# A change to a kernel

A Trainium2 kernel in raw Bass. Each change is traced through the code before it is run; then its result is given, and at the end why.

## The inputs

From the reference program:

~~~python
D_MODEL = 1024
BATCH = 1
SEQ = 256
DEPTH = 1
GRID_W = 64
CTX_LEN = 256
HEAD_DIM = 64
RWKV_WIDTH = D_MODEL
RWKV_HEADS = RWKV_WIDTH // HEAD_DIM
DECAY_LORA = 64
ICLR_LORA = 64
GATE_LORA = 128
GN_EPS = 64e-5
NORM_EPS = 1e-12
CONV_WIDTH = D_MODEL
CONV_GROUPS = CONV_WIDTH // HEAD_DIM
CONV_K = 3
N_EXPERTS = 32
TOP_K = 4
D_FF = D_MODEL
SWIGLU_LIMIT = 7.0
SWIGLU_ALPHA = 1.702
MOE_BLOCK = 256
RMS_EPS = 1e-6
K_OFF = 0
V_OFF = K_OFF + RWKV_WIDTH
DECAY_OFF = V_OFF + RWKV_WIDTH
ICLR_OFF = DECAY_OFF + 2 * DECAY_LORA
STATE_COLS = ICLR_OFF + 2 * ICLR_LORA
R_OFF = STATE_COLS
GLORA_OFF = R_OFF + RWKV_WIDTH
SHIFT_COLS = GLORA_OFF + GATE_LORA
CONV_OFF = SHIFT_COLS
GATE_OFF = CONV_OFF + 3 * CONV_WIDTH
N_IN = GATE_OFF + 2 * D_MODEL
kernel_name = 'hybrid_rwkv7_shortconv_moe_diffusion_block'
~~~

The reference program's inputs, by name, type and shape:

~~~text
x: float32 [1, 256, 1024]
c: float32 [1, 1024]
ctx: float32 [1, 256, 1024]
c_ctx: float32 [1024]
w_ada: float32 [1, 1024, 6144]
b_ada: float32 [1, 6144]
norm_pre_mix: float32 [1, 1024]
norm_post_mix: float32 [1, 1024]
norm_pre_ffn: float32 [1, 1024]
norm_post_ffn: float32 [1, 1024]
w_in: float32 [1, 1024, 8576]
mu_shift: float32 [1, 3456]
w0: float32 [1, 2, 1024]
w_decay_up: float32 [1, 2, 64, 1024]
a0: float32 [1, 2, 1024]
w_iclr_up: float32 [1, 2, 64, 1024]
k_k: float32 [1, 1024]
k_a: float32 [1, 1024]
r_k: float32 [1, 16, 64]
w_gate_up: float32 [1, 128, 1024]
ln_x_w: float32 [1, 1024]
ln_x_b: float32 [1, 1024]
conv_w: float32 [1, 3, 1024]
w_out: float32 [1, 1024, 1024]
w_router: float32 [1, 1024, 32]
b_router: float32 [1, 32]
w_exp_in: float32 [1, 32, 1024, 2048]
b_exp_in: float32 [1, 32, 2048]
w_exp_out: float32 [1, 32, 1024, 1024]
b_exp_out: float32 [1, 32, 1024]
~~~

## The kernel

This version passes the check below. Parts that the changes do not touch are left out, as marked.

~~~python
from contextlib import ExitStack, contextmanager
import numpy as np
import concourse.bass as bass
from concourse import mybir
F32 = mybir.dt.float32
F32R = mybir.dt.float32r
I32 = mybir.dt.int32
ALU = mybir.AluOpType
ACT = mybir.ActivationFunctionType
AX = mybir.AxisListType.X
P = 128
D = 1024
KT = D // P
NTOK = 256
T = 2 * NTOK
TT = NTOK // P
GRID_W = 64
C = 64
NC = T // C
NL = NC // 2
NE = 32
HALF = 64
# ... lines 23 to 29 left out
BLK = 32
DECAY_C = -0.5 * float(np.exp(-0.5))
# ... lines 32 to 35 left out
PER_TILE = [K_OFF, V_OFF, R_OFF, GA_OFF, GBR_OFF, GB_OFF, GC_OFF, XIN_OFF]
NSLOT = len(PER_TILE)
HOST_PAR = ["mu_k", "mu_v", "mu_r", "w0_0", "w0_1", "a0_0", "a0_1", "k_k", "k_a", "r_k", "ln_w", "ln_b",
            "cw0", "cw1", "cw2", "npm"]
DERIVED = ["hw0_0", "hw0_1", "ha0_0", "ha0_1", "hka", "omka", "hrk"]
MIX = ["om", "q0", "q1", "q2", "q3", "prev", "next"]
PAR = {n: i for i, n in enumerate(HOST_PAR + DERIVED + [f"{m}_{t}" for t in "kvr" for m in MIX])}
NHOST, NPAR = len(HOST_PAR), len(PAR)
CONST = {}
# ... lines 45 to 51 stand in the diff
def constants():
    out = np.zeros((P, NCONST), np.float32)
    def put(name, a):
        o, w = CONST[name]
        out[:, o:o + w] = a
    p = np.arange(P)
    put("ident", np.eye(P))
    put("ones", 1.0)
    same = (p[:, None] // C == p[None] // C).astype(np.float32)
    put("heads", same)
    put("headmean", same / C)
    put("before", (p[:, None] < p[None]).astype(np.float32))
    put("slots", np.broadcast_to(p % HALF, (P, P)))
    put("who", (p[:, None] % NE == np.arange(NE)).astype(np.float32))
    put("halves", (p[:, None] // NE == p[None] // HALF).astype(np.float32))
    put("ebefore", (p[:, None] < np.arange(HALF)[None] % NE).astype(np.float32))
    put("enum", p[:, None] % NE)
    put("cls", (p[:, None] % 4 == np.arange(4)).astype(np.float32))
    t = np.arange(T)
# ... lines 71 to 83 stand in the diff
class Region:
    def __init__(self, tensor, start, end, more=None):
        self.tensor, self.at, self.end, self.more = tensor, start, end, more
    def take(self, *shape):
        n = int(np.prod(shape))
        if self.at + n > self.end and self.more is not None:
            return self.more.take(*shape)
        v = self.tensor[:, self.at:self.at + n]
        self.at += n
        assert self.at <= self.end, (self.at, self.end)
        if len(shape) == 2:
            v = v.rearrange("p (a b) -> p a b", b=shape[1])
        if len(shape) == 3:
            v = v.rearrange("p (a b c) -> p a b c", b=shape[1], c=shape[2])
        return v
# ... lines 99 to 107 left out
class Steps:
    def __init__(self, eng, own):
        self.eng, self.own, self.count = eng, own, {}
    def __call__(self, ins, sem=None):
        sem = self.own if sem is None else sem
# ... lines 113 to 115 left out
SLOTS = 12
# ... lines 117 to 119 left out
def build(nc, a):
    with ExitStack() as ctx:
        sb = lambda n, s, dt=F32: ctx.enter_context(nc.sbuf_tensor(n, s, dt))
# ... lines 123 to 125 left out
        MT = sb("MT", [P, KT, NTOK])
        modT = sb("modT", [P, 48, 2])
        npost = sb("npost", [P, 3, KT])
        PS = ctx.enter_context(nc.psum_tensor("PS", [P, 8, 512], F32))
        zw_loaded = [ctx.enter_context(nc.semaphore(f"zw_loaded{s}")) for s in range(NSLOT)]
# ... lines 131 to 144 left out
        with nc.sbuf_tensor("arena", [P, ARENA], F32) as arena:
# ... lines 146 to 151 left out
def adaln(nc, a, k, par, xl, modT, npost, raw, arena, PS, zw, hT, free, cst, zw_loaded, **_):
    with ExitStack() as ctx:
# ... lines 154 to 172 left out
        block = ctx.enter_context(nc.Block())
# ... lines 174 to 176 left out
        def _(sp):
            sp.dma_start(cst[:, :], a["consts"]).then_inc(consts_in, 16)
            for i in range(4):
                src = a["ctx"] if i < TT else a["x"]
                t0 = (i % TT) * P
                sp.dma_start(tile_of(i), src[t0:t0 + P, :]).then_inc(x_in[i], 16)
# ... lines 183 to 242 left out
                    ins = nc.tensor.transpose(PS[:, 6, 2 * m:2 * m + 2], rows[0:2, m * P:(m + 1) * P], k("ident")[0:2, 0:2])
                ins.then_inc(cols_mm, 1)
        @block.vector
        def _(dve):
# ... lines 247 to 256 left out
            step(nc.vector.tensor_scalar(pp("hrk"), pp("r_k"), 0.5, None, ALU.mult))
# ... lines 258 to 264 left out
            for i in range(4):
# ... lines 266 to 270 left out
                for half in range(2):
                    dve.wait_ge(xt_mm, 2 * i + half + 1)
                    src = PS[:, 4 + half, :].rearrange("p (q t) -> p q t", t=P)
                    nc.vector.tensor_copy(hT[:, 4 * half:4 * half + 4, i * P:(i + 1) * P], src).then_inc(xt_ev, 1)
            dve.sem_inc(cols_ev, 1)
            with dve.Fori(0, 3) as g:
                dve.wait_ge(consts_in, 16)
                dve.wait_ge(cols_mm, g + 2)
                src = PS[:, 6, 0:32].rearrange("p (m s) -> p m s", s=2)
                nc.vector.tensor_copy(modT[:, bass.ds(g * 16, 16), :], src).then_inc(cols_ev, 1)
# ... lines 281 to 300 left out
def qshift(nc, step, z, out, col, done, ctx_tokens=True):
    t0 = NTOK if ctx_tokens else 0
    add = lambda o, i, m, s=None: step(nc.vector.scalar_tensor_tensor(
        out=o, in0=i, scalar=col(m), in1=o, op0=ALU.mult, op1=ALU.add), s)
# ... lines 305 to 319 left out
def mixing(nc, a, k, par, MT, raw, arena, PS, zw, hT, free, zw_loaded, lu_loaded, **_):
    with ExitStack() as ctx:
# ... lines 322 to 326 left out
        twT, laT, sgT = r.take(T), r.take(T), r.take(NTOK)
        k_sh, r_sh = r.take(T), r.take(NTOK)
        v_two = [r.take(T) for b in (0, 1)]
        TW, TA, CUM, E1, E2 = ([r.take(T) for d in (0, 1)] for _ in range(5))
        AL, BE, KA = ([r.take(NC, C) for d in (0, 1)] for _ in range(3))
        RH_two = [[r.take(NL, C) for d in (0, 1)] for b in (0, 1)]
        KK, KD = r.take(T), [r.take(T) for d in (0, 1)]
# ... lines 334 to 342 stand in the diff
        GAT, ZB, ZX = r.take(T), r.take(T), r.take(T)
        gy_two, cv_two = ([r.take(NTOK) for b in (0, 1)] for _ in range(2))
# ... lines 345 to 360 stand in the diff
        names += [f"{j}_{w}" for j in JOBS for w in ("mm", "ev")]
# ... lines 362 to 373 stand in the diff
        block = ctx.enter_context(nc.Block())
        @block.sync
        def _(sp):
            sp.dma_start(mu_sh, a["mu_sh"]).then_inc(mu_in, 16)
# ... lines 378 to 381 left out
            for j in range(KT):
                for s in range(NSLOT):
                    sp.wait_ge(S["z_mm"], NSLOT * j + s + 1)
                    if j < KT - 1:
                        sp.dma_start(zw[:, s, :, :], a["w_blk"][3 + (j + 1) * NSLOT + s]).then_inc(zw_loaded[s], 16)
                    else:
                        sp.dma_start(zw[:, s, :, :].rearrange("p k c -> p (k c)"), a["w_out"][s * P:(s + 1) * P, :]).then_inc(zw_loaded[s], 16)
                if j < KT - 1:
                    sp.wait_ge(S["gate_mm"], j + 1)
                    sp.dma_start(lu, a["lora_up"][j + 1]).then_inc(lu_loaded, 16)
        @block.gpsimd
# ... lines 393 to 400 stand in the diff
                for d in (0, 1):
                    pool.wait_ge(S["ta_ev"], 2 * j + d + 1)
                    step(ts(KD[d], TA[d], c_(j, "hka"), c_(j, "omka"), ALU.mult, ALU.add))
                    step(tt(KD[d], KD[d], k_sh, ALU.mult))
                    step(ts(TA[d], TA[d], 0.5, 0.5, ALU.mult, ALU.add), S["kd_dn"])
# ... lines 406 to 413 stand in the diff
                step(tt(cv[:, 1:NTOK], cv[:, 1:NTOK], ct[:, 0:NTOK - 1], ALU.add))
                step(ts(ct[:, 1:NTOK], cu[:, 1:NTOK], c_(j, "cw2"), 0.0, ALU.mult, ALU.add))
                step(tt(cv[:, 0:NTOK - 1], cv[:, 0:NTOK - 1], ct[:, 1:NTOK], ALU.add))
                step(tt(cv, cv, ZB[:, 0:NTOK], ALU.mult))
# ... lines 418 to 423 stand in the diff
            step = Steps(act, S["act_seq"])
            def mix(name, out, b, n, j):
                step(A(out, PS[:, b, 0:n], ACT.Copy, scale=c_(j, f"om_{name}")), S[f"om{name}_ev"])
            def square(j):
                act.wait_ge(S["k_dn"], j + 1)
                if j:
                    act.wait_ge(S["feat_dn"], 2 * j)
                step(A(KK, k_sh, ACT.Square, scale=c_(j, "k_k")), S["sq_ev"])
            def norm(j):
                act.wait_ge(S["ssq_dn"], j + 1)
                step(A(KK, KK, ACT.Sqrt), S["nrm_ev"])
            def features(j):
                act.wait_ge(S["z_mm"], NSLOT * j + 3)
                if j:
                    act.wait_ge(S["bon_dn"], j)
                mix("r", r_sh, R_BANK, NTOK, j)
                for d in (0, 1):
                    act.wait_ge(S["lora_mm"], 4 * j + d + 1)
                    step(A(TW[d], PS[:, LORA_BANK[d], :], ACT.Tanh, scale=0.5, bias=c_(j, f"hw0_{d}")), S["tw_ev"])
# ... lines 443 to 445 left out
                act.wait_ge(S["z_mm"], NSLOT * j + 2)
                if j > 1:
                    act.wait_ge(S["bonus_dn"], j - 1)
# ... lines 449 to 453 left out
                if j:
                    act.wait_ge(S["conv_dn"], j)
                act.wait_ge(S["z_mm"], NSLOT * j + 5)
                step(A(GAT, PS[:, GATES, :], ACT.Tanh, scale=0.5), S["gat_ev"])
                act.wait_ge(S["z_mm"], NSLOT * j + 7)
# ... lines 459 to 461 left out
            for i, o in enumerate((twT, laT, sgT)):
# ... lines 463 to 466 left out
                A(o, PS[:, SHARED_BANK[i], 0:n], ACT.Copy, scale=mx["om"][:, i:i + 1]).then_inc(shared_om, 1)
            act.wait_ge(shared_dn, 3)
            A(sgT, sgT, ACT.Sigmoid).then_inc(lora_ready, 1)
            A(twT, twT, ACT.Tanh).then_inc(lora_ready, 1)
            act.wait_ge(S["z_mm"], 1)
            mix("k", k_sh, K_BANK, T, 0)
            square(0)
            norm(0)
            features(0)
            for j in range(KT):
                def halves(job, out, d, b):
                    act.wait_ge(S[f"{job}_mm"], (1 if job == "vt" else 2) * j + d + 1)
                    src = PS[:, b, :].rearrange("p (q n) -> p q n", n=P)
                    to = out.rearrange("p (q e) c -> p q e c", e=2)
                    for h in (0, 1):
                        for e in (0, 1):
                            ins = A(to[H[h], :, e, :], src[H[e], :, H[h]], ACT.Copy)
                            if (h, e) != (1, 1):
                                step(ins)
                    step(ins, S[f"{job}_ev"])
# ... lines 487 to 531 stand in the diff
            def zblock(slot, out, t0, N, signal):
                for kt in range(KT):
                    ins = mm(out, zw[:, slot, kt, :], hT[:, kt, t0:t0 + N], start=kt == 0, stop=kt == KT - 1)
                ins.then_inc(signal, 1)
            def loaded(s, j):
                pe.wait_ge(zw_loaded[s], 16 * (j + (2 if s < 3 else 1)))
            def ahead(j, n):
# ... lines 539 to 541 left out
                if n % (2 * KT) == 0:
                    loaded(s, j)
                    if s == 0 and j > 1:
                        pe.wait_ge(S["s_dn"], (NC - 1) * (j - 1))
                    if s == 1 and j > 1:
                        pe.wait_ge(S["var_dn"], j - 1)
                        pe.wait_ge(S["bonus_dn"], j - 1)
                cols = slice(half * NTOK, (half + 1) * NTOK)
                ins = mm(PS[:, (K_BANK, V_BANK)[s], cols], zw[:, s, kt, :], hT[:, kt, cols], start=kt == 0, stop=kt == KT - 1)
                if (kt, half) == (KT - 1, 1):
                    ins.then_inc(S["z_mm"], 1)
            def squares(j):
                pe.wait_ge(S["sq_ev"], j + 1)
                mm(PS[:, K_BANK, :], k("heads"), KK, start=True, stop=True).then_inc(S["ssq_mm"], 1)
# ... lines 556 to 568 stand in the diff
            def fill(j, n):
                s, kt = 3 + n // KT, n % KT
                if kt == 0:
# ... lines 572 to 577 left out
                ins = mm(PS[:, b, half * NTOK:(half + 1) * NTOK], zw[:, s, kt, :], hT[:, kt, NTOK:T], start=kt == 0, stop=kt == KT - 1)
                if kt == KT - 1:
                    ins.then_inc(S["z_mm"], 1)
                    if s == 7:
                        mm(PS[:, XG, NTOK:T], lu[:, 2, :], sgT, start=True, stop=True).then_inc(S["gate_mm"], 1)
            for s, (t0, N) in enumerate(((0, T), (0, T), (NTOK, NTOK))):
# ... lines 584 to 588 left out
            receptance(0)
            pe.wait_ge(lora_ready, 2)
            loras(0)
# ... lines 592 to 598 stand in the diff
                        ahead(j + 1, n)
                def waits(d, *products):
                    for n in products:
                        pe.wait_ge(S[n], 2 * j + d + 1)
                def unit(job, b, d, lhsT, rhs):
                    out = bk(b, d)
                    for c in range(NC):
                        for h in (0, 1):
                            ins = mm(out[H[h], c, :], lhsT[H[h], c, :], rhs[H[h], c, :], start=True, stop=True)
                    ins.then_inc(S[f"{job}_mm"], 1)
                def turn(job, b, src):
                    for q in range(NC // 2):
                        ins = nc.tensor.transpose(PS[:, b, q * P:(q + 1) * P], src[:, 2 * q:2 * q + 2, :], k("ident"))
                    ins.then_inc(S[f"{job}_mm"], 1)
                def mean(j):
                    pe.wait_ge(S["y_ev"], j + 1)
                    mm(PS[:, EPI, NTOK:T], k("headmean"), ys, start=True, stop=True).then_inc(S["mean_mm"], 1)
                def var_and_bonus(j):
                    pe.wait_ge(S["yq_ev"], j + 1)
                    pe.wait_ge(S["yc_dn"], j + 1)
                    pe.wait_ge(S["bon_dn"], j + 1)
                    mm(PS[:, EPI, 0:NTOK], k("headmean"), yq, start=True, stop=True)
                    mm(PS[:, EPI, NTOK:T], k("heads"), bo, start=True, stop=True).then_inc(S["var_mm"], 1)
                RH = RH_two[j % 2]
# ... lines 623 to 632 stand in the diff
                for d in (0, 1):
                    if d == 0:
# ... lines 635 to 641 stand in the diff
                    unit("G3", "b", d, KA[d], AL[d])
                for d in (0, 1):
                    waits(d, "G1_ev")
                    out = bk("c", d)
                    for c in range(NL):
                        for h in (0, 1):
# ... lines 648 to 700 stand in the diff
                        pe.wait_ge(S["WT_ev"], 2 * KT)
                        pe.wait_ge(S["U0_ev"], 2 * KT)
                        pe.wait_ge(S["mt_dn"], KT - 1)
                    if n % 4 == 0:
                        loaded(kt, KT)
                    mm(PS[:, MIXED + 2 * i + half, :], MT[:, kt, i * P:(i + 1) * P],
                       zw[:, kt, 4 * half:4 * half + 4, :], start=kt == 0, stop=False, skip_group_check=True)
                def between(n, of):
                    if j < KT - 1:
                        for m in range(5 * KT * n // of, 5 * KT * (n + 1) // of):
                            fill(j + 1, m)
                    else:
# ... lines 713 to 725 stand in the diff
                    if i > 0:
                        pe.wait_ge(S["s_dn"], (NC - 1) * j + i)
                        for d in (0, 1):
                            c = order[d][i]
                            for h in (0, 1):
                                ins = mm(state(0)[H[h], d, :], WT[d][H[h], c, :], SS[H[h], d, i - 1, :], start=True, stop=True)
# ... lines 732 to 734 left out
                    if i == NC - 1:
                        break
                    for d in (0, 1):
                        c = order[d][i]
                        for h in (0, 1):
                            out = state(1)[H[h], d, :]
                            if i > 0:
                                mm(out, k("ident")[H[h], H[h]], SS[H[h], d, i - 1, :], start=d == 0, stop=False, skip_group_check=True)
                            mm(out, KTK[d][H[h], c, :], VT[H[h], c, :], start=i == 0 and d == 0, stop=False, skip_group_check=True)
                    if i > 0:
                        pe.wait_ge(S["un_dn"], (NC - 1) * j + i)
# ... lines 746 to 755 left out
                pe.wait_ge(S["read_dn"], j + 1)
                pe.wait_ge(S["un_dn"], (NC - 1) * (j + 1))
# ... lines 758 to 765 left out
                ins.then_inc(S["y_mm"], 1)
# ... lines 767 to 770 left out
        def _(dve):
            tt, ts, stt = nc.vector.tensor_tensor, nc.vector.tensor_scalar, nc.vector.scalar_tensor_tensor
# ... lines 773 to 788 left out
            def norms(j):
                dve.wait_ge(S["ssq_mm"], j + 1)
                step(ts(KK, PS[:, K_BANK, :], 1e-24, None, ALU.max), S["ssq_dn"])
                dve.wait_ge(S["nrm_ev"], j + 1)
                step(nc.vector.reciprocal(KK, KK))
                step(stt(out=KK, in0=k_sh, scalar=c_(j, "k_k"), in1=KK, op0=ALU.mult, op1=ALU.mult), S["kk_dn"])
            def features(j):
# ... lines 796 to 807 left out
                for d in (0, 1):
                    dve.wait_ge(S["kd_dn"], 2 * j + d + 1)
# ... lines 810 to 815 left out
                    step(tt(KA[d], chunks(KD[d]), chunks(E2[d]), ALU.mult))
                    yield
                    ahead, behind = (slice(1, C), slice(0, C - 1)) if d == 0 else (slice(0, C - 1), slice(1, C))
                    edge, last = (0, C - 1) if d == 0 else (C - 1, 0)
                    step(tt(AL[d][:, :, ahead], kk[:, :, ahead], e1[:, :, behind], ALU.mult))
                    yield
                    step(nc.vector.tensor_copy(AL[d][:, :, edge:edge + 1], kk[:, :, edge:edge + 1]))
                    step(nc.vector.tensor_copy(PC[:, d * NC:(d + 1) * NC].unsqueeze(2), e1[:, :, last:last + 1]))
                    yield
                    step(tt(RH[d], chunks(r_sh), e1[:, NL:NC, :], ALU.mult), S["feat_dn"])
                    yield
                    if d == 0:
                        dve.wait_ge(S["omv_ev"], j + 1)
                        yield from qshift(nc, step, PS[:, V_BANK, :], v_two[j % 2], lambda m: c_(j, m + "_v"), S["v_dn"])
            def centre(j):
                dve.wait_ge(S["mean_mm"], j + 1)
                dve.wait_ge(S["y_ev"], j + 1)
                step(tt(yc, ys, PS[:, EPI, NTOK:T], ALU.subtract), S["yc_dn"])
            def spread(j):
# ... lines 835 to 849 stand in the diff
            for _ in features(0):
                pass
            for j in range(KT):
# ... lines 853 to 865 stand in the diff
                for d in (0, 1):
                    dve.wait_ge(S["G4_mm"], 2 * j + d + 1)
# ... lines 868 to 897 stand in the diff
                        next(others, None)
                for i in range(NC):
                    w = both(order[0][i], order[1][i])
                    if i > 0:
                        dve.wait_ge(S["u_mm"], (NC - 1) * j + i)
                        step(tt(UN2[:, w, :], U2[:, w, :], state(0), ALU.subtract), S["un_dn"])
                        between(2)
                    if i == NC - 1:
                        break
                    dve.wait_ge(S["s_mm"], (NC - 1) * j + i + 1)
                    step(tt(SS[:, :, i, :], state(1), PC[:, w].unsqueeze(2).broadcast_to([P, 2, C]), ALU.mult), S["s_dn"])
# ... lines 909 to 912 left out
            spread(KT - 1)
            merge(KT - 1)
NOSLOT = 1024.0
ROWS = (0, 1, 2, 7)
def project(nc, a, k, par, xl, MT, modT, npost, raw, raw_in, arena, PS, zw, cst, zw_loaded, table, jobs, count, bin_,
            bin_loaded, rowv, **_):
    with ExitStack() as ctx:
# ... lines 920 to 933 left out
        more, rank, inside, base = r.take(1), r.take(EXTRA), r.take(EXTRA), r.take(EXTRA)
# ... lines 935 to 943 left out
        S = {n: sem("c_" + n) for n in names}
        block = ctx.enter_context(nc.Block())
# ... lines 946 to 955 left out
        def _(pe):
# ... lines 957 to 963 left out
            for m in range(8):
# ... lines 965 to 967 left out
                src = (diag if m % 2 == 0 else diag2).rearrange("p q n -> p (q n)")
                mm(PS[:, ROWS[m % 4], :], k("ones"), src, start=True, stop=True).then_inc(S["rows_mm"], 1)
# ... lines 970 to 975 left out
                    ins = nc.tensor.transpose(PS[:, 4 + kt // 4, (kt % 4) * P:(kt % 4 + 1) * P], h2[:, i, kt * P:(kt + 1) * P], k("ident"))
# ... lines 977 to 998 left out
                ins = nc.tensor.transpose(PS[0:NE, 7, i * P:(i + 1) * P], gg[:, i, :], k("ident"))
# ... lines 1000 to 1003 left out
                ins = nc.tensor.transpose(PS[0:NE, 7, (TT + i) * P:(TT + i + 1) * P], pos[:, i, :], k("ident"))
# ... lines 1005 to 1021 left out
        def _(act):
            A = nc.scalar.activation
# ... lines 1024 to 1053 left out
        def _(dve):
            tt, ts, stt = nc.vector.tensor_tensor, nc.vector.tensor_scalar, nc.vector.scalar_tensor_tensor
# ... lines 1056 to 1077 left out
            for i in range(TT):
                two = lambda v: v.rearrange("p (b n) -> p b n", b=2)
# ... lines 1080 to 1144 left out
def experts(nc, a, k, xl, MT, raw, raw_in, PS, table, jobs, count, bin_, bin_loaded, rowv, **_):
    with ExitStack() as ctx:
        sem = ctx.enter_context(phase_semaphores(nc))
        sb = lambda n, s, dt=F32: ctx.enter_context(nc.sbuf_tensor(n, s, dt))[tuple(slice(None) for _ in s)]
# ... lines 1149 to 1151 left out
        take, back, backT = sb("take", [P, TT, HALF]), sb("back", [P, TT, P]), sb("backT", [P, TT, P])
# ... lines 1153 to 1160 left out
        S = {n: sem("e_" + n) for n in names}
        H = [slice(HALF * h, HALF * h + HALF) for h in (0, 1)]
# ... lines 1163 to 1165 left out
        block = ctx.enter_context(nc.Block())
        load = lambda eng: eng.value_load(count[0:1, 0:1], min_val=NE, max_val=NJOB - 1)
        @block.sync
        def _(sp):
            n = load(sp)
            def fetch(e, s):
                src = a["w_exp"][bass.ds(e * SLOTS + s, 1)].rearrange("o p n -> p (o n)")
                sp.dma_start(raw[:, s, :], src).then_inc(raw_in[s], 16)
# ... lines 1174 to 1191 left out
        def _(pe):
# ... lines 1193 to 1225 left out
            with pe.Fori(0, n) as i:
# ... lines 1227 to 1230 left out
                pe.wait_ge(S["y_ev"], i + 1)
# ... lines 1232 to 1237 left out
                    ins = nc.tensor.transpose(PS[:, TR, q * P:(q + 1) * P], ac[:, q * P:(q + 1) * P], k("ident"))
# ... lines 1239 to 1256 left out
                    ins = nc.tensor.transpose(PS[:, TR, m * P:(m + 1) * P], back[:, m, :], k("ident"))
                ins.then_inc(S["bt_mm"], 1)
            pe.wait_ge(S["y_ev"], n + 1)
# ... lines 1260 to 1262 left out
        def _(act):
            A = nc.scalar.activation
            n = load(act)
            act.sem_inc(S["y_ev"], 1)
            act.sem_inc(S["bt_ev"], 1)
            def hg_copy(j):
                act.wait_ge(S["ga_mm"], j + 1)
                A(hgT, PS[:, HG, :].rearrange("p (q t) -> p q t", t=HALF), ACT.Copy).then_inc(S["hg_ev"], 1)
            act.wait_ge(S["cleared"], 1)
            hg_copy(0)
            with act.Fori(0, n) as i:
                act.wait_ge(S["gate_dn"], i + 1)
                A(sg, gs, ACT.Sigmoid, scale=1.702).then_inc(S["sig_ev"], 1)
                hg_copy(i + 1)
                act.wait_ge(S["at_mm"], i + 2)
                A(aT, PS[:, TR, :].rearrange("p (q t) -> p q t", t=P), ACT.Copy).then_inc(S["at_ev"], 1)
                act.wait_ge(S["sc_mm"], i + 1)
                act.wait_ge(w_used[SLOTS - 1], i + 1)
                A(y, PS[:, Y, :], ACT.Copy).then_inc(S["y_ev"], 1)
                act.wait_ge(S["bt_mm"], i + 2)
                A(backT, PS[:, TR, 0:NTOK].rearrange("p (q t) -> p q t", t=P), ACT.Copy).then_inc(S["bt_ev"], 1)
# ... lines 1284 to 1291 left out
        def _(dve):
            tt, ts, stt = nc.vector.tensor_tensor, nc.vector.tensor_scalar, nc.vector.scalar_tensor_tensor
# ... lines 1294 to 1298 left out
            def bias_of():
                ts(bsel, k("halves")[0:2 * NE], cur[0:2 * NE, 0, 2 * TT:2 * TT + 1], None, ALU.mult).then_inc(S["bsel_dn"], 1)
# ... lines 1301 to 1306 left out
            with dve.Fori(0, n) as i:
# ... lines 1308 to 1321 left out
                ts(gs, PS[:, GU, :], 7.0, None, ALU.min).then_inc(S["gate_dn"], 1)
                ts(us, PS[:, GU + 1, :], 7.0, -7.0, ALU.min, ALU.max).then_inc(S["gu_rd"], 1)
                dve.wait_ge(S["gate_dn"], i + 1)
                dve.wait_ge(S["gu_rd"], i + 1)
                stt(out=us, in0=us, scalar=1.0, in1=gs, op0=ALU.add, op1=ALU.mult).then_inc(S["up_dn"], 1)
# ... lines 1327 to 1342 left out
def layouts(inp):
# ... lines 1344 to 1347 left out
    blocks = np.stack([w_in[:, o:o + P].reshape(KT, P, P).transpose(1, 0, 2) for o in offs])
# ... lines 1349 to 1384 left out
~~~

## The check

Each version is built for the chip and then run in the instruction-level simulator with its race detector on. The run must end, and the outputs must be finite and agree with the reference within bounds. A version can fail by a data race, a semaphore race, a deadlock, NaN or inf, wrong values, a read of memory that it has not written, or a refusal by the build. The simulator fills memory that was never written with NaN and refuses most reads of bytes that still belong to an earlier tile.

## Change 1, to the kernel above

~~~diff
--- before.py
+++ after.py
@@ -45,7 +45,8 @@
 _n = 0
 for _name, _w in (("ident", P), ("ones", P), ("heads", P), ("headmean", P), ("before", P), ("slots", P),
                   ("cls", 4), ("who", NE), ("halves", P), ("ebefore", HALF), ("enum", 1), ("scan0", T), ("scan1", T),
-                  *((f"{m}{d}", C) for d in (0, 1) for m in ("nF", "eF", "nP", "sF", "iF"))):
+                  *((f"{m}{d}", C) for d in (0, 1) for m in ("sF", "iF")), ("eye", BLK), ("own", C), ("off0", 1), ("off1", 1),
+                  *((f"{m}{d}", BLK) for d in (0, 1) for m in ("nF", "nP"))):
     CONST[_name] = (_n, _w)
     _n += _w
 NCONST = _n
@@ -71,13 +72,14 @@
     put("scan0", (t % C != 0).astype(np.float32)[None])
     put("scan1", (t % C != C - 1).astype(np.float32)[None])
     s, u = (p % C)[:, None], np.arange(C)[None]
-    block = s // BLK == u // BLK
+    sb, ub = (p % BLK)[:, None], np.arange(BLK)[None]
+    put("eye", (sb == ub).astype(np.float32))
+    put("own", (s // BLK == u // BLK).astype(np.float32))
     for d in (0, 1):
         later = u > s if d == 0 else u < s
-        earlier = u < s if d == 0 else u > s
-        put(f"nF{d}", -(later & block).astype(np.float32))
-        put(f"eF{d}", (later & ~block).astype(np.float32))
-        put(f"nP{d}", -(earlier & block).astype(np.float32))
+        put(f"nF{d}", -(ub > sb if d == 0 else ub < sb).astype(np.float32))
+        put(f"nP{d}", -(ub < sb if d == 0 else ub > sb).astype(np.float32))
+        put(f"off{d}", -(p // BLK % 2 == d).astype(np.float32)[:, None])
         put(f"sF{d}", later.astype(np.float32))
         put(f"iF{d}", (later | (u == s)).astype(np.float32))
     return out
@@ -334,9 +336,13 @@
         PC_two = [r.take(2 * NC) for b in (0, 1)]
         AT, BT, KTK = ([r.take(NC, C) for d in (0, 1)] for _ in range(3))
         VT = r.take(NC, C)
-        NF, NP = ([r.take(NC, C) for d in (0, 1)] for _ in range(2))
-        EF2, KF2 = r.take(2 * NC, C), r.take(2 * NC, C)
-        EF, KF = ([v[:, d * NC:(d + 1) * NC, :] for d in (0, 1)] for v in (EF2, KF2))
+        W2, X = ([r.take(NC, C) for d in (0, 1)] for _ in range(2))
+        NF, NP = ([v[d].rearrange("p c (e t) -> p (c e) t", e=2)[:, 0:NC, :] for d in (0, 1)] for v in (W2, X))
+        YB = [r.take(NC, BLK) for d in (0, 1)]
+        EB = [r.take(NC, BLK) for d in (0, 1)]
+        U2, UN2 = r.take(2 * NC, C), r.take(2 * NC, C)
+        U0, UN = ([v[:, d * NC:(d + 1) * NC, :] for d in (0, 1)] for v in (U2, UN2))
+        KF = UN
         RB, RK = ([r.take(NL, C) for d in (0, 1)] for _ in range(2))
         YY = [r.take(NC, C) for d in (0, 1)]
         SS = r.take(2, NC - 1, C)
@@ -345,16 +351,16 @@
         ys, yc, yq, bo, cu, ct = (r.take(NTOK) for _ in range(6))
         root = r.take(1)
         chunks = lambda v: v.rearrange("p (c t) -> p c t", t=C)
-        Q0P, Q0F = [chunks(v) for v in TW], [chunks(v) for v in TA]
-        Q1P, Q1F = [chunks(v) for v in CUM], [chunks(v) for v in E2]
-        WT, X, U2, UN2 = NF, NP, EF2, KF2
-        U0, UN = EF, KF
+        small = lambda v: v[:, 0:NC * BLK].rearrange("p (c t) -> p c t", t=BLK)
+        Q0P, Q0F = [small(v) for v in TW], [small(v) for v in TA]
+        Q1P, Q1F = [small(v) for v in CUM], [small(v) for v in E2]
+        WT = W2
         TP, ET = Q0P, Q0F
         mu_in, seq0 = sem("mu_in"), sem("dve_prelude")
         shared_mm, shared_om, shared_dn, lora_ready = (sem(n) for n in ("shared_mm", "shared_om", "shared_dn", "lora_ready"))
         names = ["z_mm", "omk_ev", "omv_ev", "omr_ev", "k_dn", "v_dn", "r_dn", "lora_mm", "tw_ev", "ta_ev", "sq_ev", "ssq_mm",
                  "ssq_dn", "nrm_ev", "kk_dn", "cum_dn", "e_ev", "gate_mm", "gat_ev", "zb_ev", "zx_ev", "feat_dn", "vt_mm", "vt_ev",
-                 "bon_dn", "read_dn", "y_mm", "y_ev", "mean_mm", "yc_dn", "yq_ev", "var_mm", "var_dn", "std_ev", "bonus_dn",
+                 "bon_dn", "read_dn", "rstd_dn", "y_mm", "y_ev", "mean_mm", "yc_dn", "yq_ev", "var_mm", "var_dn", "std_ev", "bonus_dn",
                  "pool_seq", "conv_dn", "kd_dn", "rk_dn", "dve_seq", "act_seq", "y1_dn", "mt_dn", "u_mm", "un_dn", "s_mm", "s_dn"]
         JOBS = ["G1", "G2", "G3", "G4", "AT", "N2P", "N2F", "BT", "KT", "Y2", "N4P", "N4F", "Y4", "N8P", "N8F",
                 "Y8", "N16P", "Y16", "TP", "X", "ET", "Y64", "WT", "U0"]
@@ -362,12 +368,16 @@
         S = {n: sem("m_" + n) for n in names}
         order = [list(range(NC)), list(range(NL - 1, -1, -1)) + list(range(NC - 1, NL - 1, -1))]
         H = [slice(C * h, C * h + C) for h in (0, 1)]
+        G = [slice(BLK * g, BLK * g + BLK) for g in range(4)]
+        B = [slice(0, BLK), slice(BLK, C)]
         bank = {"c": (0, 1), "a": (3, 5), "b": (4, 6)}
         SHARED_BANK, K_BANK, V_BANK, R_BANK = (0, 1, 3), 2, 7, 1
         LORA_BANK, GATES, BC, XG = (3, 5, 4, 6), 3, 5, 4
         STATE_BANK, EPI = (0, 2), 7
         bk = lambda n, d: PS[:, bank[n][d], :].rearrange("p (c t) -> p c t", t=C)
+        bk32 = lambda n, d: PS[:, bank[n][d], :].rearrange("p (c t) -> p c t", t=BLK)
         k2 = lambda n: k(n).unsqueeze(1).broadcast_to([P, NC, C])
+        k32 = lambda n: k(n).unsqueeze(1).broadcast_to([P, NC, BLK])
         c_ = lambda j, n: par[:, PAR[n], j:j + 1]
         both = lambda c0, c1: slice(c0, NC + c1 + 1, NC + c1 - c0)
         state = lambda w: PS[:, STATE_BANK[w], 0:2 * C].rearrange("p (d t) -> p d t", t=C)
@@ -393,8 +403,17 @@
         def _(pool):
             step = Steps(pool, S["pool_seq"])
             tt, ts = nc.gpsimd.tensor_tensor, nc.gpsimd.tensor_scalar
+            def merge(j):
+                pool.wait_ge(S["rstd_dn"], j + 1)
+                step(tt(yc, yc, yq, ALU.mult))
+                step(ts(yc, yc, c_(j, "ln_w"), c_(j, "ln_b"), ALU.mult, ALU.add))
+                step(tt(yc, yc, bo, ALU.add))
+                step(tt(yc, yc, gy_two[j % 2], ALU.mult))
+                step(tt(MT[:, j, :], yc, cv_two[j % 2], ALU.add), S["mt_dn"])
             for j in range(KT):
                 cv, gy = cv_two[j % 2], gy_two[j % 2]
+                if j > 1:
+                    merge(j - 2)
                 pool.wait_ge(S["k_dn"], j + 1)
                 if j:
                     pool.wait_ge(S["bon_dn"], j)
@@ -406,8 +425,6 @@
                 pool.wait_ge(S["gat_ev"], j + 1)
                 pool.wait_ge(S["zb_ev"], j + 1)
                 pool.wait_ge(S["zx_ev"], j + 1)
-                if j > 1:
-                    pool.wait_ge(S["mt_dn"], j - 1)
                 step(tt(cu, ZB[:, NTOK:T], ZX[:, 0:NTOK], ALU.mult))
                 step(ts(cv, cu, c_(j, "cw1"), 0.0, ALU.mult, ALU.add))
                 step(ts(ct[:, 0:NTOK - 1], cu[:, 0:NTOK - 1], c_(j, "cw0"), 0.0, ALU.mult, ALU.add))
@@ -418,6 +435,8 @@
                 step(ts(GAT, GAT, 0.5, 0.5, ALU.mult, ALU.add))
                 step(tt(gy, GAT[:, 0:NTOK], ZX[:, NTOK:T], ALU.mult))
                 step(tt(cv, cv, GAT[:, NTOK:T], ALU.mult), S["conv_dn"])
+            merge(KT - 2)
+            merge(KT - 1)
         @block.scalar
         def _(act):
             A = nc.scalar.activation
@@ -487,45 +506,59 @@
                 def copy(job, out, d, b, scale=1.0):
                     act.wait_ge(S[f"{job}_mm"], 2 * j + d + 1)
                     step(A(out[d], bk(b, d), ACT.Copy, scale=scale), S[f"{job}_ev"])
-                def spread(j):
+                def copy32(job, out, d, b):
+                    act.wait_ge(S[f"{job}_mm"], 2 * j + d + 1)
+                    step(A(out[d], bk32(b, d)[:, 0:NC, :], ACT.Copy), S[f"{job}_ev"])
+                def square_dev(j):
                     act.wait_ge(S["yc_dn"], j + 1)
                     step(A(yq, yc, ACT.Square), S["yq_ev"])
+                def deviation(j):
                     act.wait_ge(S["var_dn"], j + 1)
                     step(A(yq, yq, ACT.Sqrt), S["std_ev"])
                 halves("vt", VT, 0, bank["a"][0])
                 if j:
-                    spread(j - 1)
-                for d in (0, 1):
-                    halves("AT", AT[d], d, bank["a"][d])
-                for d in (0, 1):
-                    copy("N2P", Q0P, d, "b")
-                for d in (0, 1):
-                    copy("N2F", Q0F, d, "c")
-                for job, out, b in (("BT", BT, "a"), ("KT", KTK, "b")):
+                    square_dev(j - 1)
+                for job, out, b in (("AT", AT, "a"), ("BT", BT, "b")):
                     for d in (0, 1):
                         halves(job, out[d], d, bank[b][d])
-                for job, out, b in (("N4P", Q1P, "a"), ("N4F", Q1F, "b"), ("N8P", Q0P, "a"), ("N8F", Q0F, "b"),
-                                    ("N16P", Q1P, "a"), ("TP", TP, "c"), ("X", X, "a"), ("ET", ET, "b"),
-                                    ("WT", WT, "a")):
-                    if job == "N8P" and j < KT - 1:
-                        act.wait_ge(S["z_mm"], NSLOT * (j + 1) + 1)
-                        act.wait_ge(S["kd_dn"], 2 * j + 2)
-                        mix("k", k_sh, K_BANK, T, j + 1)
-                    if job == "N16P" and j < KT - 1:
-                        square(j + 1)
-                    if job == "X" and j < KT - 1:
-                        norm(j + 1)
+                if j:
+                    deviation(j - 1)
+                for job, out, b in (("N2P", Q0P, "c"), ("N2F", Q0F, "a"), ("N4P", Q1P, "c"), ("N4F", Q1F, "a")):
                     for d in (0, 1):
-                        copy(job, out, d, b)
-                for d in (0, 1):
-                    copy("U0", U0, d, "b", -1.0)
+                        copy32(job, out, d, b)
+                if j < KT - 1:
+                    act.wait_ge(S["z_mm"], NSLOT * (j + 1) + 1)
+                    act.wait_ge(S["kd_dn"], 2 * j + 2)
+                    mix("k", k_sh, K_BANK, T, j + 1)
+                for job, out, b in (("N8P", Q0P, "c"), ("N8F", Q0F, "a")):
+                    for d in (0, 1):
+                        copy32(job, out, d, b)
+                if j < KT - 1:
+                    square(j + 1)
+                for d in (0, 1):
+                    copy32("N16P", Q1P, d, "c")
+                if j < KT - 1:
+                    norm(j + 1)
+                for d in (0, 1):
+                    copy32("TP", TP, d, "c")
+                for d in (0, 1):
+                    copy("X", X, d, "a")
+                for d in (0, 1):
+                    copy32("ET", ET, d, "c")
+                for d in (0, 1):
+                    halves("KT", KTK[d], d, bank["b"][d])
+                for d in (0, 1):
+                    copy("WT", WT, d, "b")
+                for d in (0, 1):
+                    copy("U0", U0, d, "c", -1.0)
                 if j < KT - 1:
                     features(j + 1)
                 step(A(root, k("ones")[:, 0:1], ACT.Sqrt))
                 act.wait_ge(S["y_mm"], j + 1)
                 step(A(ys, PS[:, EPI, 0:NTOK], ACT.Copy), S["y_ev"])
                 if j == KT - 1:
-                    spread(j)
+                    square_dev(j)
+                    deviation(j)
         @block.tensor
         def _(pe):
             mm = nc.tensor.matmul
@@ -556,13 +589,13 @@
             def receptance(j):
                 loaded(2, j)
                 if j:
-                    pe.wait_ge(S["Y64_ev"], 2 * j)
+                    pe.wait_ge(S["U0_ev"], 2 * j)
                 zblock(2, PS[:, R_BANK, 0:NTOK], NTOK, NTOK, S["z_mm"])
             def loras(j):
                 pe.wait_ge(lu_loaded, 16 * (j + 1))
                 if j:
                     pe.wait_ge(S["WT_ev"], 2 * j)
-                    pe.wait_ge(S["U0_ev"], 2 * j)
+                    pe.wait_ge(S["Y64_ev"], 2 * j)
                 for i, src in enumerate((twT, laT)):
                     for d in (0, 1):
                         mm(PS[:, LORA_BANK[2 * i + d], :], lu[H[d], i, :], src[H[d], :], start=True, stop=True).then_inc(S["lora_mm"], 1)
@@ -592,7 +625,6 @@
             squares(0)
             for n in range(5 * KT):
                 fill(0, n)
-            RUNS = {"Y8": (16, 20), "TP": (20, 24), "Y64": (24, 28), "WT": (28, 32)}
             for j in range(KT):
                 def run(start, end):
                     for n in range(start, end):
@@ -623,10 +655,27 @@
                 pe.wait_ge(S["v_dn"], j + 1)
                 pe.wait_ge(S["gat_ev"], j + 1)
                 turn("vt", bank["a"][0], chunks(v_two[j % 2]))
+                def unit32(job, b, d, lhsT, rhs):
+                    out = bk32(b, d)
+                    for c in range(NC):
+                        for g in range(4):
+                            ins = mm(out[G[g], c, :], lhsT[d][G[g], c, :], rhs[d][G[g], c, :], start=True, stop=True)
+                    ins.then_inc(S[f"{job}_mm"], 1)
+                def blocks(out, lhsT, rhs):
+                    for c in range(NC):
+                        for g in range(4):
+                            ins = mm(out[G[g], c, :], lhsT[H[g // 2], c, B[g % 2]], rhs[H[g // 2], c, B[g % 2]], start=True, stop=True)
+                    return ins
                 pe.wait_ge(S["r_dn"], j + 1)
                 for d in (0, 1):
                     waits(d, "feat_dn")
-                    unit("G1", "c", d, BE[d], AL[d])
+                    out = bk32("c", d)
+                    blocks(out, BE[d], AL[d])
+                    for c in range(NC):
+                        for h in (0, 1):
+                            ins = mm(out[G[2 * h + d], NC + c, :], BE[d][H[h], c, B[d]], AL[d][H[h], c, B[1 - d]],
+                                     start=True, stop=True)
+                    ins.then_inc(S["G1_mm"], 1)
                 run(0, 8)
                 if j:
                     mean(j - 1)
@@ -635,7 +684,7 @@
                         pe.wait_ge(S["vt_ev"], j + 1)
                     else:
                         pe.wait_ge(S["zb_ev"], j + 1)
-                    unit("G2", "a", d, AL[d], BE[d])
+                    blocks(bk32("a", d), AL[d], BE[d]).then_inc(S["G2_mm"], 1)
                 for d in (0, 1):
                     if d == 0:
                         pe.wait_ge(S["zx_ev"], j + 1)
@@ -648,53 +697,69 @@
                             mm(out[H[h], c, :], BE[d][H[h], NL + c, :], RH[d][H[h], c, :], start=True, stop=True)
                             ins = mm(out[H[h], NL + c, :], KA[d][H[h], NL + c, :], RH[d][H[h], c, :], start=True, stop=True)
                     ins.then_inc(S["G4_mm"], 1)
+                for d in (0, 1):
+                    waits(d, "G2_ev")
+                    turn("AT", bank["a"][d], AL[d])
+                for d in (0, 1):
+                    waits(d, "G3_ev")
+                    turn("BT", bank["b"][d], BE[d])
                 run(8, 16)
                 if j:
                     var_and_bonus(j - 1)
-                for d in (0, 1):
-                    waits(d, "G2_ev")
-                    turn("AT", bank["a"][d], AL[d])
-                for d in (0, 1):
-                    waits(d, "G3_ev")
-                    unit("N2P", "b", d, NF[d], NP[d])
-                for d in (0, 1):
-                    waits(d, "G4_ev")
-                    unit("N2F", "c", d, NP[d], NF[d])
-                for job, b, src, before in (("BT", "a", BE, "AT_ev"), ("KT", "b", KA, "N2P_ev")):
-                    for d in (0, 1):
-                        waits(d, before)
-                        turn(job, bank[b][d], src[d])
                 for job, b, lhsT, rhs, need in (
-                    ("Y2", "c", Q0P, YY, ("N2F_ev", "y1_dn")),
-                    ("N4P", "a", Q0F, Q0P, ("BT_ev",)),
-                    ("N4F", "b", Q0P, Q0F, ("KT_ev",)),
-                    ("Y4", "c", Q1P, YY, ("N4P_ev", "Y2_ev")),
-                    ("N8P", "a", Q1F, Q1P, ("N4F_ev",)),
-                    ("N8F", "b", Q1P, Q1F, ()),
-                    ("Y8", "c", Q0P, YY, ("N8P_ev", "Y4_ev")),
-                    ("N16P", "a", Q0F, Q0P, ("N8F_ev",)),
-                    ("Y16", "b", Q1P, YY, ("N16P_ev", "Y8_ev")),
-                    ("TP", "c", YY, None, ("Y16_ev",)),
-                    ("X", "a", KF, [VT, VT], ()),
-                    ("ET", "b", EF, TP, ("TP_ev",)),
-                    ("Y64", "c", ET, YY, ("ET_ev",)),
-                    ("WT", "a", AT, YY, ("Y64_ev", "X_ev")),
-                    ("U0", "b", YY, X, ()),
+                    ("N2P", "c", NF, NP, ("G4_ev",)),
+                    ("N2F", "a", NP, NF, ("AT_ev",)),
+                    ("Y2", "b", Q0P, YB, ("N2P_ev", "y1_dn", "BT_ev")),
+                    ("N4P", "c", Q0F, Q0P, ("N2F_ev",)),
+                    ("N4F", "a", Q0P, Q0F, ()),
+                    ("Y4", "b", Q1P, YB, ("N4P_ev", "Y2_ev")),
+                    ("N8P", "c", Q1F, Q1P, ("N4F_ev",)),
+                    ("N8F", "a", Q1P, Q1F, ()),
+                    ("Y8", "b", Q0P, YB, ("N8P_ev", "Y4_ev")),
+                    ("N16P", "c", Q0F, Q0P, ("N8F_ev",)),
+                    ("Y16", "a", Q1P, YB, ("N16P_ev", "Y8_ev")),
                 ):
-                    if job in RUNS:
-                        run(*RUNS[job])
-                    if job == "TP" and j < KT - 1:
-                        squares(j + 1)
                     for d in (0, 1):
                         waits(d, *need)
-                        if rhs is None:
-                            out = bk(b, d)
-                            for c in range(NC):
-                                for h in (0, 1):
-                                    ins = mm(out[H[h], c, :], lhsT[d][H[h], c, :], k("ident")[H[h], H[h]], start=True, stop=True)
-                            ins.then_inc(S[f"{job}_mm"], 1)
-                        else:
-                            unit(job, b, d, lhsT[d], rhs[d])
+                        unit32(job, b, d, lhsT, rhs)
+                run(16, 20)
+                if j < KT - 1:
+                    squares(j + 1)
+                for d in (0, 1):
+                    turn("KT", bank["b"][d], KA[d])
+                for d in (0, 1):
+                    waits(d, "Y16_ev")
+                    out = bk32("c", d)
+                    for c in range(NC):
+                        for h in (0, 1):
+                            g = 2 * h + d
+                            ins = mm(out[G[g], c, :], YB[d][G[g], c, :], k("ident")[G[g], G[g]], start=True, stop=True)
+                    ins.then_inc(S["TP_mm"], 1)
+                for d in (0, 1):
+                    unit("X", "a", d, KF[d], VT)
+                for d in (0, 1):
+                    waits(d, "TP_ev")
+                    out = bk32("c", d)
+                    for c in range(NC):
+                        for h in (0, 1):
+                            g = 2 * h + d
+                            ins = mm(out[G[2 * h + 1 - d], c, :], EB[d][G[g], c, :], TP[d][G[g], c, :], start=True, stop=True)
+                    ins.then_inc(S["ET_mm"], 1)
+                run(20, 26)
+                for d in (0, 1):
+                    waits(d, "ET_ev", "X_ev")
+                    out = bk32("a", d)
+                    for c in range(NC):
+                        for h in (0, 1):
+                            g = 2 * h + 1 - d
+                            ins = mm(out[G[2 * h + d], c, :], ET[d][G[g], c, :], YB[d][G[g], c, :], start=True, stop=True)
+                    ins.then_inc(S["Y64_mm"], 1)
+                run(26, 32)
+                for d in (0, 1):
+                    waits(d, "Y64_ev", "KT_ev")
+                    unit("WT", "b", d, AT[d], YY[d])
+                for d in (0, 1):
+                    unit("U0", "c", d, YY[d], X[d])
                 def out_rows(n):
                     kt, i, half = n // 4, n // 2 % 2, n % 2
                     if n == 0:
@@ -713,13 +778,12 @@
                         for m in range(28 * n // of, 28 * (n + 1) // of):
                             out_rows(m)
                 if j < KT - 1:
+                    loras(j + 1)
                     receptance(j + 1)
-                    loras(j + 1)
                 GAPS = 2 * NC - 2
                 gap = 0
                 for d in (0, 1):
                     waits(d, "WT_ev", "U0_ev")
-                pe.wait_ge(S["Y64_ev"], 2 * j + 1)
                 if j < KT - 1:
                     pe.wait_ge(S["ssq_dn"], j + 2)
                 for i in range(NC):
@@ -835,15 +899,9 @@
                 dve.wait_ge(S["var_mm"], j + 1)
                 step(ts(yq, PS[:, EPI, 0:NTOK], GN_EPS, None, ALU.add), S["var_dn"])
                 step(tt(bo, PS[:, EPI, NTOK:T], v_two[j % 2][:, NTOK:T], ALU.mult), S["bonus_dn"])
-                step(ts(bo, bo, c_(j, "ln_b"), None, ALU.add))
             def merge(j):
                 dve.wait_ge(S["std_ev"], j + 1)
-                step(nc.vector.reciprocal(yq, yq))
-                step(tt(yc, yc, yq, ALU.mult))
-                step(stt(out=yc, in0=yc, scalar=c_(j, "ln_w"), in1=bo, op0=ALU.mult, op1=ALU.add))
-                dve.wait_ge(S["conv_dn"], j + 1)
-                step(tt(yc, yc, gy_two[j % 2], ALU.mult))
-                step(tt(MT[:, j, :], yc, cv_two[j % 2], ALU.add), S["mt_dn"])
+                step(nc.vector.reciprocal(yq, yq), S["rstd_dn"])
             for _ in keys(0):
                 pass
             norms(0)
@@ -853,13 +911,14 @@
                 PC = PC_two[j % 2]
                 for d in (0, 1):
                     dve.wait_ge(S["G1_mm"], 2 * j + d + 1)
-                    step(tt(NF[d], bk("c", d), k2(f"nF{d}"), ALU.mult))
-                    step(tt(EF[d], bk("c", d), k2(f"eF{d}"), ALU.mult), S["G1_ev"])
+                    step(tt(NF[d], bk32("c", d)[:, 0:NC, :], k32(f"nF{d}"), ALU.mult))
+                    step(nc.vector.tensor_copy(EB[d], bk32("c", d)[:, NC:2 * NC, :]), S["G1_ev"])
+                    step(tt(YB[d], NF[d], k32("eye"), ALU.add), S["y1_dn"])
                 if j:
                     centre(j - 1)
                 for d in (0, 1):
                     dve.wait_ge(S["G2_mm"], 2 * j + d + 1)
-                    step(tt(NP[d], bk("a", d), k2(f"nP{d}"), ALU.mult), S["G2_ev"])
+                    step(tt(NP[d], bk32("a", d)[:, 0:NC, :], k32(f"nP{d}"), ALU.mult), S["G2_ev"])
                 for d in (0, 1):
                     dve.wait_ge(S["G3_mm"], 2 * j + d + 1)
                     step(tt(KF[d], bk("b", d), k2(f"sF{d}"), ALU.mult), S["G3_ev"])
@@ -868,30 +927,32 @@
                     kl = k(f"iF{d}").unsqueeze(1).broadcast_to([P, NL, C])
                     step(tt(RB[d], bk("c", d)[:, 0:NL, :], kl, ALU.mult))
                     step(tt(RK[d], bk("c", d)[:, NL:NC, :], kl, ALU.mult), S["G4_ev"])
+                step(tt(RK[0], RK[0], RK[1], ALU.add), S["read_dn"])
                 if j:
                     spread(j - 1)
-                for d in (0, 1):
-                    for h in (0, 1):
-                        eye = k("ident")[H[h], H[h]].unsqueeze(1).broadcast_to([C, NC, C])
-                        step(tt(YY[d][H[h]], NF[d][H[h]], eye, ALU.add), S["y1_dn"] if h else None)
-                if j:
-                    merge(j - 1)
-                for job, b in (("Y2", "c"), ("Y4", "c"), ("Y8", "c"), ("Y16", "b")):
+                for job, b in (("Y2", "b"), ("Y4", "b"), ("Y8", "b"), ("Y16", "a")):
                     for d in (0, 1):
                         dve.wait_ge(S[f"{job}_mm"], 2 * j + d + 1)
-                        step(tt(YY[d], YY[d], bk(b, d), ALU.add), S[f"{job}_ev"])
-                    if job == "Y2":
-                        step(tt(RK[0], RK[0], RK[1], ALU.add), S["read_dn"])
-                        step(tt(bo, KD[0][:, NTOK:T], KD[1][:, NTOK:T], ALU.add))
-                        step(stt(out=bo, in0=bo, scalar=c_(j, "hrk"), in1=r_sh, op0=ALU.mult, op1=ALU.mult), S["bon_dn"])
+                        step(tt(YB[d], YB[d], bk32(b, d)[:, 0:NC, :], ALU.add), S[f"{job}_ev"])
                     if job == "Y4" and j < KT - 1:
                         for _ in keys(j + 1):
                             pass
-                    if job == "Y16" and j < KT - 1:
-                        norms(j + 1)
+                for d in (0, 1):
+                    two = lambda v: v.unsqueeze(2).broadcast_to([P, NC, 2, BLK])
+                    own = k("own").rearrange("p (e t) -> p e t", t=BLK).unsqueeze(1).broadcast_to([P, NC, 2, BLK])
+                    step(tt(YY[d].rearrange("p c (e t) -> p c e t", t=BLK), two(YB[d]), own, ALU.mult))
+                if j < KT - 1:
+                    norms(j + 1)
+                if j:
+                    merge(j - 1)
                 for d in (0, 1):
                     dve.wait_ge(S["Y64_mm"], 2 * j + d + 1)
-                    step(tt(YY[d], YY[d], bk("c", d), ALU.subtract), S["Y64_ev"])
+                    to = YY[d][:, :, B[1 - d]]
+                    step(stt(out=to, in0=bk32("a", d)[:, 0:NC, :], scalar=k(f"off{d}"), in1=to, op0=ALU.mult, op1=ALU.add), S["Y64_ev"])
+                if j:
+                    dve.wait_ge(S["mt_dn"], j)
+                step(tt(bo, KD[0][:, NTOK:T], KD[1][:, NTOK:T], ALU.add))
+                step(stt(out=bo, in0=bo, scalar=c_(j, "hrk"), in1=r_sh, op0=ALU.mult, op1=ALU.mult), S["bon_dn"])
                 others = features(j + 1) if j < KT - 1 else iter(())
                 def between(n):
                     for _ in range(n):
~~~

### Trace

1. The hunks in order:
- Constants: `eF` is dropped, `nF`/`nP` become `BLK` wide, and `eye`, `own`, `off0`, `off1` are added.
- Buffers: `NF`/`NP` become views in `W2`/`X`; `YB` and `EB` are new; `KF = UN`; `Q0P`, `Q0F`, `Q1P`, `Q1F` shrink to 256 columns.
- Names: `rstd_dn`, `G`, `B`, `bk32` and `k32` are added.
- Pool: it gains `merge`, run two iterations late, and loses the `mt_dn` wait.
- ACT: the copies are reordered, and `spread` splits into `square_dev` and `deviation`.
- PE: `receptance` and `loras` waits are exchanged. G1 and G2 are blocked, the chain works on 32-blocks, and banks are reassigned. `loras` precedes `receptance`, and one `Y64_ev` wait is removed.
- DVE: masks, `YB`, the `YY` expansion, the `Y64` update, the moved `bon_dn`, and a shorter `merge`.

2. Constants. The widths for the masks were 10*64 = 640. They are now 256+32+64+2+128 = 482. `off{d}` is [P,1], -1 where `p // BLK % 2 == d`, otherwise 0. Each `put` matches its width, and every new `k(...)` name exists.

3. Space. Old `NF`, `NP`, `EF2`, `KF2` took 4096 floats. The new set takes 2048 + 512 + 512 + 2048 = 5120, so 4 KiB more per partition, with 632 bytes saved in constants. `ARENA` and the region bounds are in left-out lines, so no total can be formed. This leaves some build risk.

4. Is the algebra right? `NF` is the negated strict triangle within each 32-block, and factors 1, 2, 4, 8, 16 complete a nilpotent-32 series. `N2P = NF^T NP` is the transposed square, so `Q0P^T @ YB` gives N²Y.
Take d=0, h=0. `EB` sits in quadrant 0 (rows block 0, columns block 1) and is positive. TP gives Y00^T in quadrant 0, and ET = E^T Y00^T lands in `G[1]`. `ET^T @ YB[G[1]]` = Y00 E Y11 lands in `G[0]`, is scaled by -1 and added at `B[1]`.
For d=1, h=1: `EB` is in `G[3]`, ET in `G[2]`, the product in `G[3]`, added at `B[0]`. Both match the block inverse.

5. Are unwritten PSUM bytes read? `EB` copies columns 256..511 of all partitions, while G1 writes there only quadrants `2h+d`. At j=0 banks 0 and 1 were filled across T=512 columns by the shared products (`SHARED_BANK` 0 and 1, N = T). The rest is stale but finite, and ET reads only `G[2h+d]`. `first_mm` clears bits, not data, as the Trainium skill's PSUM page states. TP, ET and Y64 likewise copy finite leftovers (N16P, TP, X), and Y64's are multiplied by 0. No NaN source appears.

6. Bank c (0,1): G1, G4 after `G1_ev`, N2P after `G4_ev`. N4P comes after `N2F_ev`, and ACT copies both N2P halves before N2F. N8P is after `N4F_ev`, N16P after `N8F_ev`, and TP after Y16 has waited `N16P_ev`. ET is after `TP_ev`, and U0 after `ET_ev`. G1 of the next j follows the `un_dn` and `r_dn` waits. Each reader is covered.

7. Bank a (3,5): AT after `G2_ev`, N2F after `AT_ev`, N4F after the `N2F_ev` taken by N4P, N8F after `N4F_ev`. Y16 follows `N16P_ev`, later on ACT than N8F. X follows `Y16_ev`, and Y64 follows `X_ev`. Bank b (4,6): BT after `G3_ev`, Y2 after `BT_ev`, Y4 after `Y2_ev`, Y8 after `Y4_ev`, KT after the `Y8_ev` taken by Y16, WT after `KT_ev`. The lora banks wait `WT_ev` and `Y64_ev`; bank 1 waits `U0_ev`. The removed `Y64_ev` wait guarded bank 0, now covered by `U0_ev`.

8. Could different row tiles collide? In `unit32` row tile g writes quadrant g. In ET, g=0 writes quadrant 1 and g=2 writes quadrant 3. G1's blocks and its extra product use row half h for quadrants 2h, 2h+1 only. Two row tiles never share a quadrant in a bank without an evacuation wait between them; starts 0/32/64/96 are the legal ones in the TensorE page of the Trainium skill.

9. Aliases. NF lies in W2, and ACT writes `WT` after `WT_mm`, behind N2F on PE, whose products complete in order. X over NP: X_mm follows N2F. KF over UN: the X product reads it before any `un_dn` write, and the next G3 write follows `G3_mm`, behind the UN reads. `Q0P` (N2) is read by Y2, N4P, N4F before `N8P_mm`. TP lands in Q0P after Y8. ET lands in Q0F after N16P. ACT's features overwrite TW only after `U0_mm`.

10. Pool merge. At j=1 DVE runs `merge(0)`, `rstd_dn`=1, then waits `mt_dn`>=1. Pool ends iteration 1, which needs only `bon_dn`>=1 and features of j=1, and begins iteration 2 with `merge(0)`, ahead of its `k_dn` and `bon_dn` waits. At j=4, `merge(3)` stands at the top of Pool iteration 5, so `mt_dn`=4. At j=7 the wait is 7, met by `merge(KT - 2)` after the loop. `out_rows` also needs 7. No cycle in the printed lines.

11. Merge data. `yc` for j-1 is rewritten by `centre(j-1)` in iteration j; DVE passed `mt_dn`>=j-1 in iteration j-1, so `merge(j-2)` is done. `yq` follows through `yc_dn`. `bo` is rewritten in `spread(j-1)` under the same wait, and again for `bon_dn` under `mt_dn`>=j. `gy` and `cv` of parity j are read by `merge(j-2)` before Pool rewrites them.

12. Other ordering. ACT `deviation(j-1)` waits `var_dn`; PE issues `var_and_bonus` before N2P, so ACT is not blocked by its own N2P copy. `square(j+1)` needs `k_dn`, produced after Y4, while ACT already delivered N4F. `norm(j+1)` needs DVE past Y16, then `squares`; PE reaches it after `N16P_ev`. `run` covers 0..32 without a gap; n=16 needs `var_dn`>=j, given by `spread(j-1)` before Y2.

13. Operands. The `YY` expansion has free dims 8, 2, 32, three in all, which the `s3s3d3_tt` layout carries. The `Y64` stt takes one PSUM tensor and an SBUF pointer scalar. Pool's merge touches only SBUF.

14. The riskiest new access is Pool's late use of `bo`, closed by `dve.wait_ge(S["mt_dn"], j)`. The unseen arena size remains the main doubt. The printed lines point to a run that ends with correct values.

Verdict before the run: it passes the check (chance of passing: 83 in 100).

### Result

The version passed the check. It also gave the right result on a Trainium2 chip.

## Why change 1 passed

A near version failed with a data race:

~~~text
PsumBankConflict: PSUM bank conflict (core 0): PE WRITE(PS) and the earlier PE WRITE(PS) both use PSUM bank 0, partitions 32-63, and nothing orders them: the earlier instruction is PE instruction #1328 and engine PE is only synchronized with PE instructions through #1279. PSUM collision: two Tensor Engine matmuls from different row tiles (stationary operands at SBUF partitions 0 and 32, tiling mode 32x32) write the same PSUM bank quadrant (partitions 32-63 and 32-63) without ordering. The PE array runs different row tiles of one tiling mode concurrently; on trn2 this is NRT error 1004 (PSUM_COLLISION) at 4 or more fp32 columns per matmul and silently wrong sums at 1-2 columns.
[cut]
~~~

From that version to this one (the hunks that bear on the fault; 3 others are left out):

~~~diff
--- before.py
+++ after.py
@@ -340,5 +340,5 @@
         NF, NP = ([v[d].rearrange("p c (e t) -> p (c e) t", e=2)[:, 0:NC, :] for d in (0, 1)] for v in (W2, X))
         YB = [r.take(NC, BLK) for d in (0, 1)]
-        EB = [r.take(NC // 2, BLK) for d in (0, 1)]
+        EB = [r.take(NC, BLK) for d in (0, 1)]
         U2, UN2 = r.take(2 * NC, C), r.take(2 * NC, C)
         U0, UN = ([v[:, d * NC:(d + 1) * NC, :] for d in (0, 1)] for v in (U2, UN2))
@@ -667,6 +667,4 @@
                             ins = mm(out[G[g], c, :], lhsT[H[g // 2], c, B[g % 2]], rhs[H[g // 2], c, B[g % 2]], start=True, stop=True)
                     return ins
-                def place(h, c, d):
-                    return 2 * h + (d if c % 2 == 0 else 1 - d)
                 pe.wait_ge(S["r_dn"], j + 1)
                 for d in (0, 1):
@@ -676,5 +674,5 @@
                     for c in range(NC):
                         for h in (0, 1):
-                            ins = mm(out[G[place(h, c, d)], NC + c // 2, :], BE[d][H[h], c, B[d]], AL[d][H[h], c, B[1 - d]],
+                            ins = mm(out[G[2 * h + d], NC + c, :], BE[d][H[h], c, B[d]], AL[d][H[h], c, B[1 - d]],
                                      start=True, stop=True)
                     ins.then_inc(S["G1_mm"], 1)
@@ -736,5 +734,5 @@
                         for h in (0, 1):
                             g = 2 * h + d
-                            ins = mm(out[G[place(h, c, d)], c // 2, :], YB[d][G[g], c, :], k("ident")[G[g], G[g]], start=True, stop=True)
+                            ins = mm(out[G[g], c, :], YB[d][G[g], c, :], k("ident")[G[g], G[g]], start=True, stop=True)
                     ins.then_inc(S["TP_mm"], 1)
                 for d in (0, 1):
@@ -745,6 +743,6 @@
                     for c in range(NC):
                         for h in (0, 1):
-                            g = place(h, c, d)
-                            ins = mm(out[G[2 * h + 1 - d], c, :], EB[d][G[g], c // 2, :], TP[d][G[g], c // 2, :], start=True, stop=True)
+                            g = 2 * h + d
+                            ins = mm(out[G[2 * h + 1 - d], c, :], EB[d][G[g], c, :], TP[d][G[g], c, :], start=True, stop=True)
                     ins.then_inc(S["ET_mm"], 1)
                 run(20, 26)
~~~

The place most easily broken is the ET product, where `EB` crosses from one 32-row quadrant to the other. In this version `g = 2 * h + d` feeds `out[G[2 * h + 1 - d], c, :]`. For d=0, h=0, every c uses row tile 0 and writes partitions 32-63 of bank 0, and h=1 uses row tile 64 and writes 96-127. Each quadrant of the bank has one row tile in this job.

The near version took `g = place(h, c, d)`. For d=0, h=0 that is 0 at even c and 1 at odd c, both writing `G[1]`. Those are stationary operands at SBUF partitions 0 and 32 and a 32x32 product into bank 0, partitions 32-63, as the message says. It gives only an instruction number, so the ET job is likely rather than named. No other printed 32x32 job sends row tiles 0 and 32 into that quadrant without a wait: TP uses only `YB` rows `G[2 * h + d]`, and ET waits `TP_ev`. G1 contracts 64 rows.

The rule is in the message and in the Trainium skill's PSUM page: different row tiles of one tiling mode may not write one bank quadrant unordered. The full-width `EB` and `TP` let c be the column index, so rows need not alternate.

The trace in hindsight. The forecast was right. Step 8 decided it: it lists ET's row tile and output quadrant for d=0 and finds one row tile per quadrant, the property the near version lacked. Step 14 instead names the late use of `bo` as riskiest; step 11 and the `mt_dn` wait do close that.

Step 10 is false in "needs only bon_dn>=1 and features of j=1": Pool iteration 1 also waits `pool.wait_ge(S["k_dn"], j + 1)`, so `k_dn` >= 2, which DVE gives through `keys(1)` after Y4 in iteration 0. The absence of a cycle stands.

Step 3 left the arena bound open because its lines are left out; the build settles it. Step 5 rested partly on the left-out body of the shared products for bank contents at j=0; the simulator pass shows no NaN reached an output.

To carry over. When matmuls are cut into 32x32 tiles whose output quadrant differs from the operand quadrant, list for each bank and quadrant every row tile that writes it across all loop indices, and require one row tile, or a wait or an explicit drain between them.
